# A change to a kernel

A Trainium2 kernel in Tile. Each change is traced through the code before it is run; then its result is given, and at the end why.

## The inputs

From the reference program:

~~~python
D_MODEL = 1024
BATCH = 1
SEQ = 256
DEPTH = 2
GRID_W = 64
CTX_LEN = 256
DN_HEADS = 4
DN_HEAD_DIM = 128
DN_WIDTH = DN_HEADS * DN_HEAD_DIM
DN_CONV = 3
DN_CHUNK = 64
SC_WIDTH = 512
SC_CONV = 3
NA_HEADS = 8
NA_HEAD_DIM = 64
NA_WIDTH = NA_HEADS * NA_HEAD_DIM
NA_WIN_R = 8
NA_WIN_C = 16
NA_QBLK_C = 16
NA_KBLK_C = 32
D_FF = 2816
FFN_CONV = 3
N_BRANCH = 3
ROPE_BASE = 10000.0
EPS = 1e-6
IN_SPLITS = (3 * DN_WIDTH, DN_WIDTH, 2 * DN_HEADS, 2 * DN_HEADS, 3 * SC_WIDTH, 3 * NA_WIDTH, N_BRANCH * D_MODEL)
N_IN = sum(IN_SPLITS)
kernel_name = 'hybrid_dit_gdn_shortconv_natten_convffn'
_drawn_inputs = setup_inputs
def setup_inputs(seed: int = 0) -> dict:
    key = jax.random.key(seed)
    ks = jax.random.split(key, 24)
    f32 = jnp.float32
    nrm = lambda k, shape, s: jax.random.normal(k, shape, f32) * s
    dt = jnp.exp(jax.random.uniform(ks[11], (DEPTH, 2, DN_HEADS), f32, math.log(1e-3), math.log(1e-1)))
    return {
        'x': nrm(ks[0], (BATCH, SEQ, D_MODEL), 1.0),
        'c': nrm(ks[1], (BATCH, D_MODEL), 1.0),
        'ctx': nrm(ks[2], (BATCH, CTX_LEN, D_MODEL), 1.0),
        'c_ctx': nrm(ks[3], (D_MODEL,), 1.0),
        'norm1_g': 1.0 + nrm(ks[4], (DEPTH, D_MODEL), 0.02),
        'norm2_g': 1.0 + nrm(ks[5], (DEPTH, D_MODEL), 0.02),
        'w_ada': nrm(ks[6], (DEPTH, D_MODEL, 6 * D_MODEL), 0.5 * D_MODEL ** -0.5),
        'b_ada': nrm(ks[7], (DEPTH, 6 * D_MODEL), 0.01),
        'w_in': nrm(ks[8], (DEPTH, D_MODEL, N_IN), D_MODEL ** -0.5),
        'dn_conv_w': nrm(ks[9], (DEPTH, DN_CONV, 3 * DN_WIDTH), DN_CONV ** -0.5),
        'dn_a_log': jnp.log(jax.random.uniform(ks[10], (DEPTH, 2, DN_HEADS), f32, 1.0, 16.0)),
        'dn_dt_bias': dt + jnp.log(-jnp.expm1(-dt)),
        'dn_norm_g': 1.0 + nrm(ks[12], (DEPTH, DN_HEAD_DIM), 0.02),
        'sc_conv_w': nrm(ks[13], (DEPTH, SC_CONV, SC_WIDTH), SC_CONV ** -0.5),
        'na_rpb': nrm(ks[14], (DEPTH, NA_HEADS, 2 * NA_WIN_R - 1, 2 * NA_WIN_C - 1), 0.1),
        'w_pa': nrm(ks[15], (DEPTH, DN_WIDTH, D_MODEL), DN_WIDTH ** -0.5),
        'w_pb': nrm(ks[16], (DEPTH, SC_WIDTH, D_MODEL), SC_WIDTH ** -0.5),
        'w_pc': nrm(ks[17], (DEPTH, NA_WIDTH, D_MODEL), NA_WIDTH ** -0.5),
        'w_o': nrm(ks[18], (DEPTH, D_MODEL, D_MODEL), D_MODEL ** -0.5),
        'w_up': nrm(ks[19], (DEPTH, D_MODEL, 2 * D_FF), D_MODEL ** -0.5),
        'ffn_conv_w': nrm(ks[20], (DEPTH, FFN_CONV, 2 * D_FF), FFN_CONV ** -0.5),
        'ffn_conv_b': nrm(ks[21], (DEPTH, 2 * D_FF), 0.01),
        'w_down': nrm(ks[22], (DEPTH, D_FF, D_MODEL), D_FF ** -0.5),
        'final_norm_g': 1.0 + nrm(ks[23], (D_MODEL,), 0.02),
    }
def setup_inputs(seed=0):
    import zlib
    import numpy as np
    out = dict(_drawn_inputs(seed))
    spreads = {}
    factors = {'norm1_g': 4.775,
     'norm2_g': 19.992,
     'b_ada': 3.095,
     'dn_norm_g': 63.229,
     'na_rpb': 200.0,
     'ffn_conv_b': 42.687,
     'final_norm_g': 22.92}
    for name, (base, spread) in spreads.items():
        noise = np.random.default_rng([zlib.crc32(name.encode()), seed]).standard_normal(out[name].shape)
        drawn = base * np.exp(spread * noise) if base else spread * noise
        out[name] = jnp.asarray(drawn.astype(out[name].dtype))
    for name, factor in factors.items():
        out[name] = (out[name] * factor).astype(out[name].dtype)
    return out
~~~

## The kernel

This version passes the check below. Parts that the changes do not touch are left out, as marked.

~~~python
from contextlib import ExitStack, nullcontext
import numpy as np
import concourse.bass as bass
import concourse.tile as tile
from concourse import mybir
from concourse._compat import with_exitstack
F32 = mybir.dt.float32
F32R = mybir.dt.float32r
AF = mybir.ActivationFunctionType
ALU = mybir.AluOpType
AX = mybir.AxisListType
PSUM = bass.MemoryType.PSUM
P = 128
D = 1024
KD = D // P
L = 2
T = 256
N2 = 2 * T
NH = 4
C = 64
NAH = 8
FT = 22
EPS = 1e-6
NEG = -1e30
_PAR = {}
_o = 0
for _n, _w in (("n1g", 8), ("n2g", 8), ("bada", 48), ("dnc", 36), ("scc", 12), ("fcw", 132), ("fcb", 44),
               ("dng", 1), ("dtb", 8), ("alog", 8), ("fng", 8)):
    _PAR[_n] = (_o, _o + _w)
    _o += _w
NPAR = _o
_CON = {}
_o = 0
for _n, _w in (("ident", 128), ("triS0", 128), ("triS1", 128), ("triI0", 128), ("triI1", 128), ("loc0", 64),
               ("loc1", 64), ("half", 2), ("sel", 32), ("one", 7), ("fold", 16), ("fold2", 8), ("cos", 256), ("sin", 256)):
    _CON[_n] = (_o, _o + _w)
    _o += _w
NCON = _o
TB = {"tmp": 3, "tg": 2}
WR, WS = 3, 4
YSP = (1, 0)
PRB = (3, 2)
NPX = 1
QW = (0, 0)
QX = 2
NT = (2, 2)
PINT = (1, 0)
TRK = (1, 1)
CUT = (((1, 1), (1, 1), (2, 1), (1, 2)), ((1, 1), (1, 1), (2, 2), (1, 1)))
GBK = (0,)
PRE = (12, 13, 14, 15, 20, 21)
ADS = (12, 7, 5)
ADH = 0
CTO, CTD = (2, 0), 1
NC0, NUP, HLE = 4, 2, 0
SQT, SQ0 = 4, 1
RQE, OTE, ATE, KDQ, KDC = (0, 0), 1, 0, 0, 0
BRO = (0, 1, 2)
SPIN = (0, 0)
FILL = ((3, 0, 0, 0), (0, 3, 2, 2))
AOF, AOE = 4, 0
UT = 0
QO = (0, 1)
LOE = ((0, 0, 3, 0), (4, 2, 3, 2))
PB = (3, 3, 2)
NQ, NK, NV, GK, GQ, GV, SCT, ZT, GT = 0, 4, 8, 12, 16, 20, 24, 36, 40
@with_exitstack
def trunk(ctx, tc, xin, cin, con, par, w_ad0, w_ada, w_in, w_ab, bias, w_p, w_o, w_up, w_dn, out, dbg=None):
    nc = tc.nc
    V, A, G, PE = nc.vector, nc.scalar, nc.gpsimd, nc.tensor
    RQ = [(V, G)[i] for i in RQE]
    st = ctx.enter_context(tc.tile_pool(name="st", bufs=1))
    wp = ctx.enter_context(tc.tile_pool(name="wp", bufs=2))
    pp = ctx.enter_context(tc.tile_pool(name="pp", bufs=PB[0], space=PSUM))
    pg = ctx.enter_context(tc.tile_pool(name="pg", bufs=PB[1], space=PSUM))
    pq = ctx.enter_context(tc.tile_pool(name="pq", bufs=PB[2], space=PSUM))
    cst = st.tile([P, NCON], F32, name="cst")
    G.dma_start(cst, con)
    pars = []
    for l in range(L):
        t = st.tile([P, NPAR], F32, name=f"par{l}")
        G.dma_start(t, par[l])
        pars.append(t)
    def K(name, a=None, b=None):
        s, e = _CON[name]
        return cst[:, s:e]
    ident = K("ident")
    halfc = K("half")
# ... lines 89 to 93 left out
    dummy = st.tile([P, 1], F32, name="dummy")
    epsc = st.tile([P, 1], F32, name="epsc")
    V.memset(epsc, EPS)
    nAs = [st.tile([P, 8], F32, name=f"nA{l}") for l in range(L)]
    def dump(name, ap):
        if dbg is not None and name in dbg:
            nc.sync.dma_start(dbg[name], ap)
    def tmp(name, tag="tmp"):
        return wp.tile([P, 512], F32, tag=tag, bufs=TB[tag], name=name)
    def pbank(name):
        return pp.tile([P, 512], F32, tag="pp", name=name)
    def gbank(name):
        return pg.tile([P, 512], F32, tag="pg", name=name)
    def abank(name):
        return pq.tile([P, 512], F32, tag="pq", name=name)
    def wraw(src, n, name):
        t = wp.tile([P, 1024], F32, tag="wraw", bufs=WR, name=name)
        nc.sync.dma_start(t[:, :n], src)
        return t[:, :n]
    def araw(src):
        t = wp.tile([P, 1024], F32, tag="araw", bufs=2, name="araw")
        nc.sync.dma_start(t, src)
        return t
    lo_n, lo_every, cuts = [0], [0], [(1, 1)]
    def wsplit(src, k, m=128, pool=None, bufs=WS, dst=None):
        raw = wraw(src.rearrange("p a b -> p (a b)"), k * m, "wr").rearrange("p (a b) -> p a b", b=m)
        pool = wp if pool is None else pool
        if dst is not None:
            hi, lo = dst
        else:
            hi = pool.tile([P, 8, 128], F32R, tag="whi", bufs=bufs, name="whi")[:, :k, :m]
            lo = pool.tile([P, 8, 128], F32R, tag="wlo", bufs=bufs, name="wlo")[:, :k, :m]
        lo_n[0] += 1
        E_ = G if lo_every[0] and lo_n[0] % lo_every[0] == 0 else V
        na, nb = cuts[0] if k == KD and m == P else (1, 1)
        for i in range(na):
            c = slice(i * k // na, (i + 1) * k // na)
            A.copy(hi[:, c], raw[:, c])
        for i in range(nb):
            c = slice(i * k // nb, (i + 1) * k // nb)
            E_.tensor_tensor(lo[:, c], raw[:, c], hi[:, c].bitcast(F32), ALU.subtract)
        return hi, lo
    def split(hi, lo, src):
        A.copy(hi, src)
        V.tensor_tensor(lo, src, hi.bitcast(F32), ALU.subtract)
    def mm3(ps, w, xh, xl, k, n, first, last):
        hi, lo = w
        for i in range(k):
            PE.matmul(ps, hi[:, i, :], xh[:, i, n], start=first and i == 0, stop=False)
            PE.matmul(ps, hi[:, i, :], xl[:, i, n], start=False, stop=False)
            mm = PE.matmul(ps, lo[:, i, :], xh[:, i, n], start=False, stop=last and i == k - 1)
        return mm
    ALLN, LAT = slice(0, N2), slice(T, N2)
    def left(name, l):
        return tc.tile_pool(name=f"{name}{l}", bufs=1, reuse_waits="tile")
    def right(name, l):
        return tc.tile_pool(name=f"{name}{l}", bufs=1, side="right", reuse_waits="tile")
    X0 = ExitStack()
    x = X0.enter_context(left("x0", 0)).tile([P, KD, N2], F32, name="x0")
    a0p = X0.enter_context(left("a0", 0))
    s0p = X0.enter_context(left("s0", 0))
    cc = st.tile([P, KD, 32], F32, name="cc")
    nc.sync.dma_start(cc, cin)
    A.activation(cc, cc, AF.Silu)
    mods = [st.tile([P, 2, 48], F32, name=f"mod{l}") for l in range(L)]
    def ada_first(q, pool):
        ps = abank("adaps")
        for k2 in range(4):
            r = pool.tile([P, 1024], F32, tag="a0", bufs=16, name="a0")
            nc.sync.dma_start(r, w_ad0[q, k2])
            for kk in range(2):
                k = 2 * k2 + kk
                for t in range(4):
                    c0 = kk * 512 + t * 128
                    PE.matmul(ps[32 * t : 32 * t + 32, :P], cc[:, k, :], r[:, c0 : c0 + P], start=k == 0, stop=k == KD - 1)
        yield
        row = tmp("adarow")
        kp = tc.keep_in_program_order
        kp(A.copy(row[:, :P], ps[:, :P]))
        pt = abank("adapt")
        kp(PE.matmul(pt[:, :8], row[:, :P], K("fold2"), start=True, stop=True))
        ptv = pt[:, :8].rearrange("p (a j i) -> p i a j", a=2, j=2)
        s0 = _PAR["bada"][0]
        part = lambda ap: ap.rearrange("p (a j) -> p a j", a=2)[:, :, 2 * q : 2 * q + 2]
        for i in range(2):
            kp(V.tensor_tensor(part(mods[0][:, i, 0:16]), ptv[:, i], part(pars[0][:, s0 : s0 + 16]), ALU.add))
        yield
    def ada_all():
        pairs = ((0, 1), (0, 2), (1, 0), (1, 1), (1, 2))
        steps = [(2 * (g - 1 if l == 0 else g + 2), k) for l, g in pairs for k in range(KD)]
        def load():
            if steps:
                g, k = steps.pop(0)
                return [araw(w_ada[g + a, k]) for a in range(2)]
        nxt = load()
        for l, g in pairs:
            ps = abank("adaps")
            for k in range(KD):
                yield
                for a in range(2):
                    for t in range(2):
                        c = 64 * a + 32 * t
                        PE.matmul(ps[c : c + 32, :], cc[:, k, :], nxt[a][:, t * 512 : t * 512 + 512], start=k == 0, stop=k == KD - 1)
                nxt = load()
            row = tmp("adarow")
            A.copy(row, ps)
            pt = abank("adapt")
            for b in range(4):
                PE.matmul(pt[:, 8 * b : 8 * b + 8], row[:, b * P : b * P + P], K("fold2"), start=True, stop=True)
            ptv = pt[:, :32].rearrange("p (b t i) -> p i t b", t=4, i=2)
            s0 = _PAR["bada"][0] + g * 16
            for i in range(2):
                V.tensor_tensor(mods[l][:, i, g * 16 : g * 16 + 16].rearrange("p (t b) -> p t b", b=4), ptv[:, i],
                                pars[l][:, s0 : s0 + 16].rearrange("p (t b) -> p t b", b=4), ALU.add)
        yield
    OTB = (pbank, gbank, abank)[OTE]
    ATC, KDE, NAX = (A.copy, V.tensor_copy, G.tensor_copy)[ATE], (V, G)[KDQ], 1
    KD2 = (A.copy, V.tensor_copy, G.tensor_copy)[KDC]
    ada_gen = ada_all()
    ada_at, ada_on = [0], []
    def ada_to(n):
        if not ada_on:
            ada_on.append(1)
            next(ada_gen)
        while ada_at[0] < n:
            next(ada_gen)
            ada_at[0] += 1
    st_n = [0]
    class Stat:
        def __init__(self, sa, n, cut=None):
            self.sa, self.n, self.w = sa, n, n.stop - n.start
            self.parts = [n]
            if cut is not None:
                m = (n.start + n.stop) // 2
                self.parts = [slice(m, n.stop), slice(n.start, m)]
            self.ps, self.sq = {}, {}
        def add(self, x, j, p=None):
            sa = self.sa
            t = self.n if p is None else self.parts[p]
            c = slice(t.start - self.n.start, t.stop - self.n.start)
            if j == 0:
                A.activation(sa[:, c], x[:, j, t], AF.Square)
                return
            if not p:
                self.sq[j] = tmp("sq")
            sq = self.sq[j]
            A.activation(sq[:, c], x[:, j, t], AF.Square)
            if j == (SQT if st_n[0] else SQ0):
                A.activation(dummy, sq[:, 0:1], AF.Sqrt)
            st_n[0] += j == KD - 1
            if j < KD - 1:
                V.tensor_tensor(sa[:, c], sa[:, c], sq[:, c], ALU.add)
            for q, m in enumerate(self.parts):
                if j < KD - 2 or p not in (None, q):
                    continue
                if j == KD - 2:
                    self.ps[q] = (gbank if q else abank)("stat")
                nt, b0 = (m.stop - m.start) // P, (m.start - self.n.start) // P
                for b in range(nt):
                    PE.matmul(self.ps[q][:, 0:nt], (sa, sq)[j - KD + 2][:, (b0 + b) * P : (b0 + b + 1) * P], one[:, 3 - b : 3 - b + nt],
                              start=j == KD - 2 and b == 0, stop=j == KD - 1 and b == nt - 1)
    def rstd_bc(stat, p):
        nt = (stat.parts[p].stop - stat.parts[p].start) // P
        sm = wp.tile([P, 16], F32, tag="nsm", bufs=1, name="nsm")
        A.activation(sm[:, 0:nt], stat.ps[p][:, 0:nt], AF.Sqrt, scale=1.0 / D, bias=epsc)
        V.reciprocal(sm[:, 4 : 4 + nt], sm[:, 0:nt])
        bank = gbank("nbc")
        for b in reversed(range(nt)):
            PE.transpose(bank[:, b * P : b * P + P], sm[:, 4 + b : 5 + b].to_broadcast([P, P]), ident)
        return bank
    class Norm:
        def __init__(self, stat, x, l, gname, sc_idx, sh_idx, hh, hl):
            self.stat, self.x, self.l, self.hh, self.hl = stat, x, l, hh, hl
            self.gs, self.sc, self.sh = _PAR[gname][0], sc_idx * 8, sh_idx * 8
            self.mc = wp.tile([P, 2, 8], F32, tag="mcol", bufs=2, name="mcol")
            self.bc, self.done = {}, 0
        def scales(self, j):
            for i in range(2):
                V.scalar_tensor_tensor(self.mc[:, i, j : j + 2], mods[self.l][:, i, self.sc + j : self.sc + j + 2], 1.0,
                                       pars[self.l][:, self.gs + j : self.gs + j + 2], ALU.add, ALU.mult)
        def rstd(self, p):
            self.bc[p] = rstd_bc(self.stat, p)
        def chunk(self, p, j):
            n, hx, x, hh, hl = self.stat.parts[p], tmp("hx"), self.x, self.hh, self.hl
            pieces = [n] if n.stop <= T or n.start >= T else [LAT, slice(0, T)]
            for tk in pieces:
                i = int(tk.start < T)
                a = slice(tk.start - n.start, tk.stop - n.start)
                hv = hx[:, a]
                sh = mods[self.l][:, i, self.sh + j : self.sh + j + 1]
                V.scalar_tensor_tensor(hv, x[:, j, tk], self.mc[:, i, j : j + 1], self.bc[p][:, a], ALU.mult, ALU.mult)
                A.activation(hh[:, j, tk], hv, AF.Identity, bias=sh)
                (G if HLE and j % HLE == 1 else V).scalar_tensor_tensor(hl[:, j, tk], hv, sh, hh[:, j, tk].bitcast(F32), ALU.add, ALU.subtract)
    def conv3(dst, ps, wc, nseg, b=None):
        pv = ps.rearrange("p (s t) -> p s t", t=T)[:, :nseg, :]
        if b is None:
            A.activation(dst, pv, AF.Copy, scale=wc(1))
        else:
            A.activation(dst, pv, AF.Identity, scale=wc(1), bias=b)
        V.scalar_tensor_tensor(dst[:, :, 1:T], pv[:, :, 0 : T - 1], wc(0), dst[:, :, 1:T], ALU.mult, ALU.add)
        V.scalar_tensor_tensor(dst[:, :, 0 : T - 1], pv[:, :, 1:T], wc(2), dst[:, :, 0 : T - 1], ALU.mult, ALU.add)
    def pcol(l, name, i):
        s, _ = _PAR[name]
        return pars[l][:, s + i : s + i + 1]
# ... lines 298 to 300 left out
    hh = hp.tile([P, KD, N2], F32R, name="hh")
    hl = hp.tile([P, KD, N2], F32R, name="hl")
    stat = Stat(a0p.tile([P, N2], F32, name="sa"), ALLN)
    for j in range(KD):
        stat.add(x, j)
    for l in range(L):
        last = l == L - 1
        NA_ = LAT if last else ALLN
        NW = NA_.stop - NA_.start
        N0 = NA_.start
        SQ = (1,) if last else (0, 1)
        ns = len(SQ)
        OW = slice(0, NW)
        pre = {}
        lo_every[0], cuts[0] = LOE[l][0], CUT[l][0]
        wab = tmp("wab", "tg")[:, : KD * 32].rearrange("p (a b) -> p a b", b=32).bitcast(F32R)
        adf = {}
        def before(q):
            if l == 0:
                if q == 0:
                    adf[0] = ada_first(0, a0p)
                    next(adf[0])
                next(adf[q])
                if q < 3:
                    adf[q + 1] = ada_first(q + 1, a0p)
                    next(adf[q + 1])
            if q == QW[l]:
                raw = wraw(w_ab[l].rearrange("p a b -> p (a b)"), KD * 16, "wr").rearrange("p (a b) -> p a b", b=16)
                A.copy(wab[:, :, 0:16], raw)
                V.tensor_tensor(wab[:, :, 16:32], raw, wab[:, :, 0:16].bitcast(F32), ALU.subtract)
                for i in range(NT[l]):
                    pre[GK + i] = wsplit(w_in[l, GK + i], KD)
            if q == QX and l == 0:
                for i in range(NT[l], NT[l] + NPX):
                    pre[PRE[i]] = wsplit(w_in[l, PRE[i]], KD, pool=s0p, bufs=NPX)
        first = {}
        def pin(mm, on):
            if on and PINT[l]:
                tc.keep_in_program_order(mm)
        ends = {}
        def ab_chunk(k, n):
            mms = [(hh, 32), (hl, 16)]
            for i, (x_, w) in enumerate(mms if k == 0 else mms[::-1]):
                mm = PE.matmul(first["ab"][:w, n], wab[:, k, :w], x_[:, k, n], start=k == 0 and w == 32, stop=k == KD - 1 and w == 32)
                pin(mm, i == 0)
            return mm
        def mm3_chunk(t, k, n):
            hi, lo = pre[t]
            for i, (a, b) in enumerate(((hi, hh), (hi, hl), (lo, hh))):
                mm = PE.matmul(first[t][:, n], a[:, k, :], b[:, k, n], start=k == 0 and i == 0, stop=k == KD - 1 and i == 2)
                pin(mm, i == 0)
            return mm
        def after(j, p, n):
            if j < 2 * QW[l]:
                return
            if not first:
                first["ab"] = pbank("pab")
# ... lines 358 to 360 left out
            if TRK[l]:
                todo = [(t, k) for k in range(0 if j == 2 * QW[l] else j, j + 1) for t in ts]
            else:
                todo = [(t, k) for t in ts for k in range(KD)] if j == KD - 1 else []
            for t, k in todo:
                with tc.issue_after(ends[t, p - 1].ins) if p and k == 0 else nullcontext():
                    ends[t, p] = ab_chunk(k, n) if t == "ab" else mm3_chunk(t, k, n)
            if l == 1 and p == len(stat.parts) - 1:
                ada_to(16 + sum(ADS[:2]) + (j + 1) * ADS[2] // KD)
        if l == 0:
            norm = Norm(stat, x, l, "n1g", 1, 0, hh, hl)
        for p, n in enumerate(stat.parts):
            norm.rstd(p) if p not in norm.bc else None
            for j in range(KD):
                if j % 2 == 0 and p == 0:
                    before(j // 2)
                    if j >= norm.done:
# ... lines 378 to 384 left out
        def proj(ti, n, name="prj", bank=pbank):
            if ti in first:
                return first.pop(ti)
            w = pre.pop(ti) if ti in pre else wsplit(w_in[l, ti], KD)
            ps = bank(name)
            mm3(ps[:, : n.stop - n.start], w, hh, hl, KD, n, True, True)
            return ps
        RX = ExitStack()
        rp = RX.enter_context(left("r", l))
        q_ = rp.tile([P, NH, NW], F32, name="q_")
        y_b = rp.tile([P, 4, NW], F32, name="y_b")
        ktok = rp.tile([P, 2, 2, NH, P], F32, name="ktok")
        KX = ExitStack()
        k_ = KX.enter_context(left("kx", l)).tile([P, NH, N2], F32, name="k_")
        GX = ExitStack()
        gv = GX.enter_context(left("gv", l))
        v_ = gv.tile([P, NH, N2], F32, name="v_")
        BX = ExitStack()
        gk = BX.enter_context(right("gk", l))
        SX = ExitStack()
        g1 = SX.enter_context(right("g1", l))
        vpr = g1.tile([P, 2, 2, NH, P], F32, name="vpr")
        cols = gk.tile([P, 736], F32, name="cols")
        oacc = gk.tile([P, ns, 2, NH, P], F32, name="oacc")
        attn = g1.tile([P, 2, ns, 2, NH, C], F32, name="attn")
        wts = [g1.tile([P, NH, P], F32, name=f"wt{o}") for o in range(2)]
        ats = [g1.tile([P, NH, P], F32, name=f"at{i}") for i in range(2)]
        for t in wts + ats:
            G.memset(t, 0.0)
        Tf = g1.tile([P, 2, 16, 32], F32, name="Tf")
        Zc = g1.tile([P, 16, 32], F32, name="Zc")
        co = [0]
        def col(n):
            v = cols[:, co[0] : co[0] + n]
            co[0] += n
            assert co[0] <= 736, co[0]
            return v
        def gproj(ti, dst, ci, n):
            for i in range(4):
                ps = proj(ti + i, n, bank=gbank if ti == GK and i in GBK else pbank)
                dv = dst[:, i].rearrange("p (s t) -> p s t", t=T)
                conv3(dv, ps, lambda tap: pcol(l, "dnc", tap * 12 + ci + i), dv.shape[1])
            A.activation(dst, dst, AF.Silu)
        def rope(xx, E_):
            for hv in range(2):
                hs_ = slice(2 * hv, 2 * hv + 2)
                r1 = tmp("r1", "tg").rearrange("p (h t) -> p h t", t=T)
                r2_ = tmp("r2", "tg").rearrange("p (h t) -> p h t", t=T)
                E_.tensor_tensor(r2_[0:64], xx[64:128, hs_], sinT[64:128].unsqueeze(1).to_broadcast([64, 2, T]), ALU.mult)
                E_.tensor_tensor(r2_[64:128], xx[0:64, hs_], sinT[0:64].unsqueeze(1).to_broadcast([64, 2, T]), ALU.mult)
                V.tensor_tensor(r1, xx[:, hs_], cosT.unsqueeze(1).to_broadcast([P, 2, T]), ALU.mult)
                V.tensor_tensor(xx[:, hs_], r1, r2_, ALU.add)
# ... lines 437 to 453 left out
        def paired(src, n):
            dst = col(8 * n)
            dv, sv = (ap.rearrange("p (x b h) -> p x b h", b=2, h=4) for ap in (dst, src))
            V.tensor_copy(dst[0:64], src[0:64])
            for b in range(2):
                V.tensor_copy(dv[64:128, :, b], sv[64:128, :, 1 - b])
            return dst
# ... lines 461 to 515 left out
        def ci_(o, s, b, h):
            return ((o * 2 + s) * 2 + b) * 4 + h
        PX = ExitStack()
        prx = PX.enter_context(right("prx", l))
        X = prx.tile([P, 2, 2, 2, NH, C], F32, name="X")
        E = prx.tile([P, 2, 2, 2, NH, C], F32, name="E")
        def gram(dst, si, s, p, rsrc, c0):
            pk = gbank("gram")
            t0 = s * T + p * P
            for h in range(NH):
                for hf in range(2):
                    a = 64 * hf
                    PE.matmul(pk[a : a + 64, h * 64 : (h + 1) * 64], k_[:, h, t0 + a : t0 + a + 64], rsrc[:, h, c0 + a : c0 + a + 64],
                              start=True, stop=True)
            gr = pk[:, :256].rearrange("p (h c) -> p h c", c=64)
            for o in range(2):
                V.tensor_tensor(dst[:, o, si, p], gr, E[:, o, s, p], ALU.mult)
# ... lines 533 to 563 left out
        Bk = wp.tile([P, 1024], F32, tag="araw", bufs=2, name="Bk").rearrange("p (a b) -> p a b", b=32)
        tm = prb.tile([P, 256], F32, name="tm")
        Tl = prb.tile([P, 2, 16, 32], F32, name="Tl")
        ax = wp.tile([P, 1024], F32, tag="araw", bufs=2, name="ax").rearrange("p (x m c) -> p x m c", x=2, c=32)
        Tt, Yc = ax[:, 0], ax[:, 1]
        XL = Tl
# ... lines 570 to 586 left out
        def totok(src, dst):
            for s in range(2):
                for p in range(2):
                    pt = gbank("tk")
                    for h in range(NH):
                        PE.transpose(pt[:, h * 128 : (h + 1) * 128], src[:, h, s * T + p * P : s * T + p * P + P], ident)
                    for hf in range(2):
                        rs = slice(64 * hf, 64 * hf + 64)
                        b = p if hf == 0 else 1 - p
                        A.copy(dst[rs, s, b].rearrange("p h d -> p (h d)"), pt[rs, :])
# ... lines 597 to 621 left out
        T_ = [Tf[:, 0], Tf[:, 1]]
        TT_ = [Tl[:, 0], Tt]
# ... lines 624 to 644 left out
            def fproj(ti):
                hi, lo = wsplit(w_in[l, ti], KD)
                ps = pbank("prj")
                for k in range(KD):
                    for i, (a, b) in enumerate(((hi, hh), (hi, hl), (lo, hh))):
                        mm = PE.matmul(ps[:, OW], a[:, k, :], b[:, k, NA_], start=k == 0 and i == 0, stop=k == KD - 1 and i == 2)
                        if in_scan[0]:
                            tc.keep_in_program_order(mm)
                        yield ps
# ... lines 654 to 669 left out
        def fill(n):
            for _ in range(n * FILL[l][3]):
                next(sc_gen, None)
        def mm(*a, **k):
            i_ = PE.matmul(*a, **k)
            if SPIN[l]:
                tc.keep_in_program_order(i_)
        def build(s, n):
# ... lines 678 to 694 left out
            if not (s == 1 and n == 3):
                kd = sc_.tile([P, NH, P], F32, tag="kd", bufs=2, name="kd")
                KDE.tensor_tensor(kd, ktok[:, s, b], esuf[:, c0 : c0 + 4].unsqueeze(2).to_broadcast([P, NH, P]), ALU.mult)
            return wt, atx, kd
        S = None
        built = build(0, 0)
        late = []
        def run_late():
            while late:
                late.pop(0)()
        for s in range(2):
            for n in range(4):
# ... lines 707 to 715 left out
                if not fin:
                    Sn = sc_.tile([P, NH, 2, P], F32, tag="S", bufs=2, name="S")
# ... lines 718 to 720 left out
                for hs, gs in grp:
# ... lines 722 to 730 left out
                    rr = sc_.tile([P, 2, P], F32, tag="rr", bufs=2, name="rr")
# ... lines 732 to 739 left out
                for (hs, gs), pa, rr in zip(grp, pas, rrs):
                    vn = sc_.tile([P, 2, P], F32, tag="vn", bufs=2, name="vn")
# ... lines 742 to 749 left out
                if want_o:
                    pos = []
                    for hs, gs in grp:
                        po = abank("po2")
                        pos.append(po)
                        if S is not None:
                            ot = oacc[:, si, b, gs] if n < 2 else sc_.tile([P, 2, P], F32, tag="ot", bufs=2, name="ot")
# ... lines 757 to 781 left out
                        def add_out(ov=ov, po=po, ot=ot, first=S is None, n=n):
                            pov = po[:, 256:].rearrange("p (h d) -> p h d", d=128)
                            if first:
                                V.tensor_copy(ov, pov)
                            else:
                                V.tensor_tensor(ov, ov, pov, ALU.add)
                                if n >= 2:
                                    G.tensor_tensor(ov, ov, ot, ALU.add)
# ... lines 790 to 792 left out
                if not fin:
                    S = Sn
# ... lines 795 to 833 left out
        MX = ExitStack()
        ys, yhl = {1: y_b, 0: y_a, 2: y_c}, {}
        def ysplit(br):
            for i in range(4):
                split(yhl[br][0][:, i], yhl[br][1][:, i], ys[br][:, i])
        if last:
            yp_ = MX.enter_context(right("yp", l))
            yt = lambda name, pool: pool.tile([P, 4, NW], F32R, name=name)
            yhl[1] = yt("yh1", yp_), yt("yl1", yp_)
            yhl[0] = yt("yh0", yp_), yt("yl0", yp_)
        with left("at", l) as at:
            for i in range(4):
# ... lines 846 to 849 left out
                bt = at.tile([P, 2, 6, 64], F32, tag="bt", bufs=1, name="bt")
                G.dma_start(bt.rearrange("p a b c -> p (a b c)"), bias[l, i])
                kk = at.tile([P, 2, N2], F32R, tag="kk", bufs=2, name="kk")
                kl = at.tile([P, N2], F32R, tag="kl", bufs=2, name="kl")
                qq = at.tile([P, 2, NW], F32R, tag="qq", bufs=2, name="qq")
                ps = proj(NK + i, ALLN)
                hb = [slice(0, 64), slice(64, 128)]
                for hs in range(2):
                    A.copy(kk[hb[hs], hs], ps[hb[hs]])
                for hs in range(2):
                    V.tensor_tensor(kl[hb[hs]], ps[hb[hs]], kk[hb[hs], hs].bitcast(F32), ALU.subtract)
                    KD2(kk[hb[1 - hs], hs], ps[hb[hs]])
                ps = proj(NQ + i, NA_)
                for hs in range(2):
                    A.activation(qq[hb[hs], hs], ps[hb[hs], :NW], AF.Copy, scale=0.125)
                for hs in range(2):
                    V.scalar_tensor_tensor(qq[hb[1 - hs], hs], ps[hb[hs], :NW], 0.125, qq[hb[hs], hs].bitcast(F32), ALU.mult, ALU.subtract)
                if i % 2 == 0:
                    vh = at.tile([P, 2, KD, P], F32R, tag="vh", bufs=1, name="vh")
                    vl = at.tile([P, 2, KD, P], F32R, tag="vl", bufs=1, name="vl")
                    vtok = wp.tile([P, 1024], F32, tag="araw", bufs=2, name="vtok").rearrange("p (a b) -> p a b", b=2 * P)
                    for a in range(2):
                        wsplit(w_in[l, NV + i + a], KD, dst=(vh[:, a], vl[:, a]))
                    for b in range(4):
                        ps = pbank("pv")
                        n = slice(b * P, b * P + P)
                        for k in range(KD):
                            PE.matmul(ps[:, : 2 * P], hh[:, k, n], vh[:, :, k, :], start=k == 0, stop=False)
                            PE.matmul(ps[:, : 2 * P], hl[:, k, n], vh[:, :, k, :], start=False, stop=False)
                            PE.matmul(ps[:, : 2 * P], hh[:, k, n], vl[:, :, k, :], start=False, stop=k == KD - 1)
                        A.copy(vtok[:, b], ps[:, : 2 * P])
                for si, s in enumerate(SQ):
                    nkt = 4 if s == 1 else 2
                    nk = nkt * P
                    po = abank("po")
                    for t in range(2):
                        for hs in range(2):
# ... lines 887 to 891 left out
                            pr = at.tile([P, 512], F32, tag="pr", bufs=PRB[l], name="pr")
                            sm = at.tile([P, 8], F32, tag="asm", bufs=4, name="asm")
                            V.tensor_reduce(sm[:, 0:1], pl[:, 0:T], AX.X, ALU.max)
                            if s == 1:
# ... lines 896 to 899 left out
                                V.tensor_scalar(sm[:, 2:3], sm[:, 0:1], sm[:, 1:2], -1.0, ALU.max, ALU.mult)
                                A.activation(pr[:, T:], pr[:, T:], AF.Exp, bias=sm[:, 2:3], accum_out=sm[:, 3:4])
                            else:
                                V.tensor_scalar(sm[:, 2:3], sm[:, 0:1], -1.0, None, ALU.mult)
                            A.activation(pr[:, :T], pl[:, :T], AF.Exp, bias=sm[:, 2:3], accum_out=sm[:, 4:5])
                            if s == 1:
                                V.tensor_tensor(sm[:, 4:5], sm[:, 3:4], sm[:, 4:5], ALU.add)
                            V.reciprocal(sm[:, 5:6], sm[:, 4:5])
                            V.tensor_scalar(pr[:, :nk], pr[:, :nk], sm[:, 5:6], None, ALU.mult)
                            ptp = abank("ptp")
                            for b in range(nkt):
                                PE.transpose(ptp[:, b * 128 : (b + 1) * 128], pr[:, b * 128 : (b + 1) * 128], ident)
                            pts = at.tile([P, 512], F32, tag="pts", bufs=2, name="pts")
                            A.copy(pts[:, :nk], ptp[:, :nk])
                            for b in range(nkt):
                                PE.matmul(po[rb, t * P : t * P + P], vtok[:, b, i % 2 * P + hs * 64 : i % 2 * P + hs * 64 + 64], pts[:, b * 128 : (b + 1) * 128],
                                          start=b == 0, stop=b == nkt - 1)
                    V.tensor_copy(y_c[:, i, si * T : (si + 1) * T], po[:, :T])
            dump(f"y_c{l}", y_c)
        lo_every[0], cuts[0] = LOE[l][3], CUT[l][3]
        ada_to(40 * l)
        KX.close()
        ylp = RX.enter_context(left("yl", l))
        if last:
            yhl[2] = yt("yh2", ylp), yt("yl2", ylp)
        else:
            yp_ = MX.enter_context(right("yp", l))
            for br in BRO:
                yhl[br] = tuple((ylp if br == 0 and n == "l" else yp_).tile([P, 4, NW], F32R, name=f"y{n}{br}") for n in "hl")
        mp = MX.enter_context(right("mg", l))
        mh = mp.tile([P, KD, NW], F32R, name="mh")
        ml = mp.tile([P, KD, NW], F32R, name="ml")
        for j in range(KD):
            acc = tmp("acc")
            for bi, br in enumerate(BRO):
                ps = proj(GT + 3 * j + br, NA_)
                gt = tmp("gt", "tg")[:, OW]
                A.activation(gt, ps[:, OW], AF.Sigmoid)
                w = wsplit(w_p[l, j, br], 4)
                if j == 0 and (not last or br == 2 or YSP[br] > 3):
                    ysplit(br)
                py = gbank("pyp")
                mm3(py[:, OW], w, yhl[br][0], yhl[br][1], 4, OW, True, True)
                if bi == 0:
                    V.tensor_tensor(acc[:, OW], py[:, OW], gt, ALU.mult)
                else:
                    V.tensor_tensor(gt, py[:, OW], gt, ALU.mult)
                    V.tensor_tensor(acc[:, OW], acc[:, OW], gt, ALU.add)
                if l == 0:
                    ada_to(min(16, max(0, (3 * j + bi + 1 - AOF) * 16 // (24 - AOF - AOE))))
            split(mh[:, j], ml[:, j], acc[:, OW])
        RX.close()
        if l == 0:
            x = ctx.enter_context(left("x", 0)).tile([P, KD, N2], F32, name="x")
            for j in range(KD):
                nc.sync.dma_start(x[:, j], xin[:, j])
        def residual(ps, j, gi, n):
            for tk in [n] if n.stop <= T or n.start >= T else [slice(0, T), LAT]:
                i = int(tk.start < T)
                V.scalar_tensor_tensor(x[:, j, tk], ps[:, tk.start - N0 : tk.stop - N0], mods[l][:, i, gi * 8 + j : gi * 8 + j + 1],
                                       x[:, j, tk], ALU.mult, ALU.add)
        def last_tiles(js, mms, gi, norm):
            banks = {j: pbank("pcut") for j in js}
            for p, n in enumerate(norm.stat.parts):
                with tc.issue_after(end.ins) if p else nullcontext():
                    for j in js:
                        end = mms(banks[j], j, n)
                for j in js:
                    residual(banks[j], j, gi, n)
                    norm.stat.add(x, j, p)
                norm.rstd(p)
                if p == 0:
                    for j in range(0, KD, 2):
                        norm.scales(j)
                    for j in range(NC0):
                        norm.chunk(0, j)
            norm.done = NC0
        SA = ExitStack()
        cut = CTO[l]
        stat = Stat(SA.enter_context(left("sa", l)).tile([P, NW], F32, name="sa"), NA_, cut or None)
# ... lines 980 to 995 left out
        with right("f", l) as fp:
            fh = fp.tile([P, FT, NW], F32R, name="fh")
            fl = fp.tile([P, FT, NW], F32R, name="fl")
            ups = {}
            def up(i, ab):
                w = wsplit(w_up[l, i, ab], KD)
                ps = pbank("pup") if ab == 0 else gbank("pup2")
                return w, ps
            for p, n in enumerate(stat.parts):
# ... lines 1005 to 1010 left out
                for t in ((0, 0), (0, 1), (1, 0), (1, 1))[:NUP]:
# ... lines 1012 to 1014 left out
                    with tc.issue_after(ups[t, 0].ins) if p else nullcontext():
                        ups[t, 0] = mm3(ps[:, n.start - N0 : n.stop - N0], w, hh, hl, KD, n, True, True)
            for i in range(FT):
                uv = []
                for ab in range(2):
                    if (i, ab) in ups:
                        ps = ups[i, ab][1]
                    else:
                        w, ps = up(i, ab)
                        mm3(ps[:, OW], w, hh, hl, KD, NA_, True, True)
                    u = fp.tile([P, NW], F32, tag="u", bufs=6, name="u") if l == 1 else tmp("u", "tg" if ab == UT else "tmp")
                    ti = ab * FT + i
                    conv3(u.rearrange("p (s t) -> p s t", t=T), ps, lambda tap: pcol(l, "fcw", tap * 44 + ti), ns, b=pcol(l, "fcb", ti))
                    uv.append(u)
                A.activation(uv[0], uv[0], AF.Silu)
                V.tensor_tensor(uv[0], uv[0], uv[1], ALU.mult)
                split(fh[:, i], fl[:, i], uv[0])
                if not last:
                    ada_to(16 + (i + 1) * ADS[0] // FT)
            cut = 0 if last else CTD
            stat = Stat((fp.tile([P, NW], F32, tag="u", bufs=6, name="sa") if l == 1 else tmp("sa", "tg")), NA_, cut or None)
            norm = None if last else Norm(stat, x, l + 1, "n1g", 1, 0, hh, hl)
            dks = ((0, 8), (8, 8), (16, 6))
            dsplit = lambda j: [wsplit(w_dn[l, j][:, k0 : k0 + kn], kn) for k0, kn in dks]
            def dmm(ps, j, n, w):
                nw = slice(n.start - N0, n.stop - N0)
                for (k0, kn), w in zip(dks, dsplit(j) if w is None else w):
                    mm = mm3(ps[:, nw], w, fh[:, k0 : k0 + kn], fl[:, k0 : k0 + kn], kn, nw, k0 == 0, k0 == 16)
                return mm
            for j in range(KD):
                if j == KD - 1 and cut:
                    ada_to(16 + ADS[0] + ADS[1])
                    w = dsplit(j)
                    last_tiles([j], lambda ps, j, n: dmm(ps, j, n, w), 5, norm)
                    break
                ps = pbank("pdn")
                for (k0, kn) in dks:
                    w = wsplit(w_dn[l, j][:, k0 : k0 + kn], kn)
                    mm3(ps[:, OW], w, fh[:, k0 : k0 + kn], fl[:, k0 : k0 + kn], kn, OW, k0 == 0, k0 == 16)
                if not last:
                    ada_to(16 + ADS[0] + min(ADS[1], (j + 1) * ADS[1] // (KD - ADH)))
                residual(ps, j, 5, NA_)
                stat.add(x, j)
                if last:
                    A.activation(x[:, j, LAT], x[:, j, LAT], AF.Copy, scale=pcol(0, "fng", j))
        dump(f"x{l}", x)
    bc = rstd_bc(stat, 0)
    for j in range(0, KD, 2):
        xv = x[:, j : j + 2, LAT]
        V.tensor_tensor(xv, xv, bc[:, :T].unsqueeze(1).to_broadcast([P, 2, T]), ALU.mult)
        nc.sync.dma_start(out[:, j : j + 2], xv)
def _consts():
    c = np.zeros((P, NCON), np.float32)
    def put(name, a):
        s, e = _CON[name]
        c[:, s:e] = a
# ... lines 1071 to 1076 left out
        before = i[:, None] < i[None, :]
        after = i[:, None] > i[None, :]
# ... lines 1079 to 1097 left out
def _prep(x, c, ctx, c_ctx, norm1_g, norm2_g, w_ada, b_ada, w_in, dn_conv_w, dn_a_log, dn_dt_bias, dn_norm_g, sc_conv_w,
# ... lines 1099 to 1111 left out
    par = np.zeros((L, P, NPAR), np.float32)
    def put(l, name, a):
        s, e = _PAR[name]
        par[l, :, s:e] = a
    for l in range(L):
        put(l, "n1g", f(norm1_g)[l].reshape(8, P).T)
        put(l, "n2g", f(norm2_g)[l].reshape(8, P).T)
        put(l, "bada", f(b_ada)[l].reshape(48, P).T)
        dn = f(dn_conv_w)[l][:, np.concatenate([qkv_cols["k"], qkv_cols["q"], qkv_cols["v"]])]
        put(l, "dnc", dn.reshape(36, P).T)
        put(l, "scc", f(sc_conv_w)[l].reshape(12, P).T)
        put(l, "fcw", f(ffn_conv_w)[l].reshape(132, P).T)
        put(l, "fcb", f(ffn_conv_b)[l].reshape(44, P).T)
        put(l, "dng", f(dn_norm_g)[l][:, None])
        for name, a in (("dtb", f(dn_dt_bias)[l]), ("alog", f(dn_a_log)[l])):
            put(l, name, np.concatenate([np.broadcast_to(a.reshape(1, 8), (64, 8)), np.broadcast_to(a[::-1].reshape(1, 8), (64, 8))], 0))
        put(l, "fng", f(final_norm_g).reshape(8, P).T)
    r["par"] = par
    wa = f(w_ada)
    r["w_ad0"] = wa[0, :, :2048].reshape(4, 2, P, 2, 4, 2, P).transpose(4, 0, 2, 1, 3, 5, 6).reshape(4, 4, P, 1024)
    wr = wa.reshape(L, KD, P, 6, 1024).transpose(0, 3, 1, 2, 4)
    r["w_ada"] = np.concatenate([wr[0, 2:], wr[1]], 0)
    wi = f(w_in)
    o_z, o_a, o_b, o_sc, o_na, o_g = 1536, 2048, 2056, 2064, 3600, 5136
    order = [o_na + np.arange(1536)]
    order += [qkv_cols["k"], qkv_cols["q"], qkv_cols["v"]]
    for i in range(4):
        b = np.arange(i * 128, (i + 1) * 128)
        order += [o_sc + 512 + b, o_sc + 1024 + b, o_sc + b]
    order.append(o_z + np.arange(512))
    for j in range(KD):
        b = np.arange(j * 128, (j + 1) * 128)
        order += [o_g + b, o_g + 1024 + b, o_g + 2048 + b]
    order = np.concatenate(order)
    tl = lambda w, k: w.reshape(L, k, P, -1, P).transpose(0, 3, 2, 1, 4)
    r["w_in"] = tl(wi[:, :, order], KD)
    r["w_ab"] = wi[:, :, o_a : o_a + 16].reshape(L, KD, P, 16).transpose(0, 2, 1, 3)
    r["w_p"] = np.stack([tl(f(w), 4) for w in (w_pa, w_pb, w_pc)], 2)
    r["w_o"] = tl(f(w_o), KD)
    r["w_up"] = tl(f(w_up), KD).reshape(L, 2, FT, P, KD, P).transpose(0, 2, 1, 3, 4, 5)
    r["w_dn"] = tl(f(w_down), FT)
    rl, cq = np.arange(P) // 64, np.arange(P) % 64
    slot, ck = np.arange(6), np.arange(64)
    dr_ = (slot[None, :] - 2 - rl[:, None]) + 7
    dc = ck[None, :] - cq[:, None] + 15
    cs = np.clip(cq - 8, 0, 48)
    ok = (ck[None, :] >= cs[:, None]) & (ck[None, :] < cs[:, None] + 16)
    g = f(na_rpb)[:, :, dr_[:, :, None], np.clip(dc, 0, 30)[:, None, :]]
    g = np.where(ok[None, None, :, None, :], g, np.float32(NEG))
    r["bias"] = g.reshape(L, 4, 2, P, 6, 64).transpose(0, 1, 3, 2, 4, 5).reshape(L, 4, P, -1)
    return {k: np.ascontiguousarray(v) for k, v in r.items()}
_ORDER = ["xin", "cin", "con", "par", "w_ad0", "w_ada", "w_in", "w_ab", "bias", "w_p", "w_o", "w_up", "w_dn"]
def kernel(**inputs):
    import concourse.bacc as _bacc
    from concourse.bass_utils import run_bass_kernel_spmd as _run
    arrays = _prep(**{k: np.asarray(v) for k, v in inputs.items()})
    nc = _bacc.Bacc("TRN2", target_bir_lowering=False, num_devices=1)
    args = [nc.dram_tensor(n, arrays[n].shape, F32, kind="ExternalInput").ap() for n in _ORDER]
    o = nc.dram_tensor("yout", (P, KD, T), F32, kind="ExternalOutput").ap()
    with tile.TileContext(nc) as tc:
        trunk(tc, *args, o)
    r = _run(nc, [{n: arrays[n] for n in _ORDER}], core_ids=[0])
    y = np.asarray(r.results[0]["yout"])
    return np.ascontiguousarray(y.transpose(2, 1, 0).reshape(1, T, D))
~~~

## The check

Each version is built for the chip and then run in the instruction-level simulator with its race detector on. The run must end, and the outputs must be finite and agree with the reference within bounds. A version can fail by a data race, a semaphore race, a deadlock, NaN or inf, wrong values, a read of memory that it has not written, or a refusal by the build. The simulator fills memory that was never written with NaN and refuses most reads of bytes that still belong to an earlier tile. Tile gives a tile its slot at its first write; tiles of one tag take their slots in the order in which the code first writes them, while other ready work may be reordered; a deadlock over slots is found when the kernel is built.

## Change 1, to the kernel above

~~~diff
--- before.py
+++ after.py
@@ -37,7 +37,7 @@
     _o += _w
 NCON = _o
 TB = {"tmp": 3, "tg": 2}
-WR, WS = 3, 4
+WR, WS = 3, 3
 YSP = (1, 0)
 PRB = (3, 2)
 NPX = 1
@@ -49,8 +49,7 @@
 CUT = (((1, 1), (1, 1), (2, 1), (1, 2)), ((1, 1), (1, 1), (2, 2), (1, 1)))
 GBK = (0,)
 PRE = (12, 13, 14, 15, 20, 21)
-ADS = (12, 7, 5)
-ADH = 0
+ADT = (8, 24, 16, 32)
 CTO, CTD = (2, 0), 1
 NC0, NUP, HLE = 4, 2, 0
 SQT, SQ0 = 4, 1
@@ -58,14 +57,13 @@
 BRO = (0, 1, 2)
 SPIN = (0, 0)
 FILL = ((3, 0, 0, 0), (0, 3, 2, 2))
-AOF, AOE = 4, 0
 UT = 0
 QO = (0, 1)
 LOE = ((0, 0, 3, 0), (4, 2, 3, 2))
 PB = (3, 3, 2)
 NQ, NK, NV, GK, GQ, GV, SCT, ZT, GT = 0, 4, 8, 12, 16, 20, 24, 36, 40
 @with_exitstack
-def trunk(ctx, tc, xin, cin, con, par, w_ad0, w_ada, w_in, w_ab, bias, w_p, w_o, w_up, w_dn, out, dbg=None):
+def trunk(ctx, tc, xin, cin, cbin, con, par, w_ad0, w_ada, w_in, w_ab, bias, w_p, w_o, w_up, w_dn, out, dbg=None):
     nc = tc.nc
     V, A, G, PE = nc.vector, nc.scalar, nc.gpsimd, nc.tensor
     RQ = [(V, G)[i] for i in RQE]
@@ -152,7 +150,7 @@
     x = X0.enter_context(left("x0", 0)).tile([P, KD, N2], F32, name="x0")
     a0p = X0.enter_context(left("a0", 0))
     s0p = X0.enter_context(left("s0", 0))
-    cc = st.tile([P, KD, 32], F32, name="cc")
+    cc = a0p.tile([P, KD, 32], F32, name="cc")
     nc.sync.dma_start(cc, cin)
     A.activation(cc, cc, AF.Silu)
     mods = [st.tile([P, 2, 48], F32, name=f"mod{l}") for l in range(L)]
@@ -178,33 +176,26 @@
         for i in range(2):
             kp(V.tensor_tensor(part(mods[0][:, i, 0:16]), ptv[:, i], part(pars[0][:, s0 : s0 + 16]), ALU.add))
         yield
+    cb = st.tile([P, 2, D], F32, name="cb")
+    macc = st.tile([P, 2, 8], F32, name="macc")
     def ada_all():
-        pairs = ((0, 1), (0, 2), (1, 0), (1, 1), (1, 2))
-        steps = [(2 * (g - 1 if l == 0 else g + 2), k) for l, g in pairs for k in range(KD)]
+        steps = [(l, a, b) for l in range(L) for a in range(0 if l else 2, 6) for b in range(8)]
+        todo = list(range(len(steps)))
         def load():
-            if steps:
-                g, k = steps.pop(0)
-                return [araw(w_ada[g + a, k]) for a in range(2)]
+            if todo:
+                return araw(w_ada[todo.pop(0)])
         nxt = load()
-        for l, g in pairs:
-            ps = abank("adaps")
-            for k in range(KD):
-                yield
-                for a in range(2):
-                    for t in range(2):
-                        c = 64 * a + 32 * t
-                        PE.matmul(ps[c : c + 32, :], cc[:, k, :], nxt[a][:, t * 512 : t * 512 + 512], start=k == 0, stop=k == KD - 1)
-                nxt = load()
-            row = tmp("adarow")
-            A.copy(row, ps)
-            pt = abank("adapt")
-            for b in range(4):
-                PE.matmul(pt[:, 8 * b : 8 * b + 8], row[:, b * P : b * P + P], K("fold2"), start=True, stop=True)
-            ptv = pt[:, :32].rearrange("p (b t i) -> p i t b", t=4, i=2)
-            s0 = _PAR["bada"][0] + g * 16
-            for i in range(2):
-                V.tensor_tensor(mods[l][:, i, g * 16 : g * 16 + 16].rearrange("p (t b) -> p t b", b=4), ptv[:, i],
-                                pars[l][:, s0 : s0 + 16].rearrange("p (t b) -> p t b", b=4), ALU.add)
+        for l, a, b in steps:
+            yield
+            for i in range(1 if l == L - 1 and a >= 2 else 2):
+                prod = tmp("aprod").bitcast(mybir.dt.bfloat16)
+                V.scalar_tensor_tensor(prod, nxt, 1.0, cb[:, i], ALU.mult, ALU.mult, accum_out=macc[:, i, b : b + 1])
+            nxt = load()
+            if b == 7:
+                n = 1 if l == L - 1 and a >= 2 else 2
+                s0 = _PAR["bada"][0] + a * 8
+                V.tensor_tensor(mods[l][:, :n, a * 8 : a * 8 + 8], macc[:, :n],
+                                pars[l][:, s0 : s0 + 8].unsqueeze(1).to_broadcast([P, n, 8]), ALU.add)
         yield
     OTB = (pbank, gbank, abank)[OTE]
     ATC, KDE, NAX = (A.copy, V.tensor_copy, G.tensor_copy)[ATE], (V, G)[KDQ], 1
@@ -321,6 +312,9 @@
                     adf[0] = ada_first(0, a0p)
                     next(adf[0])
                 next(adf[q])
+                if q == 3:
+                    nc.sync.dma_start(cb, cbin)
+                    A.activation(cb, cb, AF.Silu)
                 if q < 3:
                     adf[q + 1] = ada_first(q + 1, a0p)
                     next(adf[q + 1])
@@ -365,8 +359,6 @@
             for t, k in todo:
                 with tc.issue_after(ends[t, p - 1].ins) if p and k == 0 else nullcontext():
                     ends[t, p] = ab_chunk(k, n) if t == "ab" else mm3_chunk(t, k, n)
-            if l == 1 and p == len(stat.parts) - 1:
-                ada_to(16 + sum(ADS[:2]) + (j + 1) * ADS[2] // KD)
         if l == 0:
             norm = Norm(stat, x, l, "n1g", 1, 0, hh, hl)
         for p, n in enumerate(stat.parts):
@@ -864,6 +856,8 @@
                     A.activation(qq[hb[hs], hs], ps[hb[hs], :NW], AF.Copy, scale=0.125)
                 for hs in range(2):
                     V.scalar_tensor_tensor(qq[hb[1 - hs], hs], ps[hb[hs], :NW], 0.125, qq[hb[hs], hs].bitcast(F32), ALU.mult, ALU.subtract)
+                if l == 0:
+                    ada_to((i + 1) * ADT[0] // 4)
                 if i % 2 == 0:
                     vh = at.tile([P, 2, KD, P], F32R, tag="vh", bufs=1, name="vh")
                     vl = at.tile([P, 2, KD, P], F32R, tag="vl", bufs=1, name="vl")
@@ -917,7 +911,8 @@
                     V.tensor_copy(y_c[:, i, si * T : (si + 1) * T], po[:, :T])
             dump(f"y_c{l}", y_c)
         lo_every[0], cuts[0] = LOE[l][3], CUT[l][3]
-        ada_to(40 * l)
+        if l == 0:
+            ada_to(ADT[0])
         KX.close()
         ylp = RX.enter_context(left("yl", l))
         if last:
@@ -946,7 +941,7 @@
                     V.tensor_tensor(gt, py[:, OW], gt, ALU.mult)
                     V.tensor_tensor(acc[:, OW], acc[:, OW], gt, ALU.add)
                 if l == 0:
-                    ada_to(min(16, max(0, (3 * j + bi + 1 - AOF) * 16 // (24 - AOF - AOE))))
+                    ada_to(ADT[0] + (3 * j + bi + 1) * ADT[1] // 24)
             split(mh[:, j], ml[:, j], acc[:, OW])
         RX.close()
         if l == 0:
@@ -1030,7 +1025,7 @@
                 V.tensor_tensor(uv[0], uv[0], uv[1], ALU.mult)
                 split(fh[:, i], fl[:, i], uv[0])
                 if not last:
-                    ada_to(16 + (i + 1) * ADS[0] // FT)
+                    ada_to(sum(ADT[:2]) + (i + 1) * ADT[2] // FT)
             cut = 0 if last else CTD
             stat = Stat((fp.tile([P, NW], F32, tag="u", bufs=6, name="sa") if l == 1 else tmp("sa", "tg")), NA_, cut or None)
             norm = None if last else Norm(stat, x, l + 1, "n1g", 1, 0, hh, hl)
@@ -1043,7 +1038,7 @@
                 return mm
             for j in range(KD):
                 if j == KD - 1 and cut:
-                    ada_to(16 + ADS[0] + ADS[1])
+                    ada_to(sum(ADT))
                     w = dsplit(j)
                     last_tiles([j], lambda ps, j, n: dmm(ps, j, n, w), 5, norm)
                     break
@@ -1052,7 +1047,7 @@
                     w = wsplit(w_dn[l, j][:, k0 : k0 + kn], kn)
                     mm3(ps[:, OW], w, fh[:, k0 : k0 + kn], fl[:, k0 : k0 + kn], kn, OW, k0 == 0, k0 == 16)
                 if not last:
-                    ada_to(16 + ADS[0] + min(ADS[1], (j + 1) * ADS[1] // (KD - ADH)))
+                    ada_to(sum(ADT[:3]) + (j + 1) * ADT[3] // KD)
                 residual(ps, j, 5, NA_)
                 stat.add(x, j)
                 if last:
@@ -1129,8 +1124,9 @@
     r["par"] = par
     wa = f(w_ada)
     r["w_ad0"] = wa[0, :, :2048].reshape(4, 2, P, 2, 4, 2, P).transpose(4, 0, 2, 1, 3, 5, 6).reshape(4, 4, P, 1024)
-    wr = wa.reshape(L, KD, P, 6, 1024).transpose(0, 3, 1, 2, 4)
-    r["w_ada"] = np.concatenate([wr[0, 2:], wr[1]], 0)
+    wr = wa.reshape(L, D, 48, P).transpose(0, 2, 3, 1)
+    r["w_ada"] = np.concatenate([wr[0, 16:], wr[1]], 0)
+    r["cbin"] = np.broadcast_to(np.stack([f(c)[0], f(c_ctx)]), (P, 2, D))
     wi = f(w_in)
     o_z, o_a, o_b, o_sc, o_na, o_g = 1536, 2048, 2056, 2064, 3600, 5136
     order = [o_na + np.arange(1536)]
@@ -1160,7 +1156,7 @@
     g = np.where(ok[None, None, :, None, :], g, np.float32(NEG))
     r["bias"] = g.reshape(L, 4, 2, P, 6, 64).transpose(0, 1, 3, 2, 4, 5).reshape(L, 4, P, -1)
     return {k: np.ascontiguousarray(v) for k, v in r.items()}
-_ORDER = ["xin", "cin", "con", "par", "w_ad0", "w_ada", "w_in", "w_ab", "bias", "w_p", "w_o", "w_up", "w_dn"]
+_ORDER = ["xin", "cin", "cbin", "con", "par", "w_ad0", "w_ada", "w_in", "w_ab", "bias", "w_p", "w_o", "w_up", "w_dn"]
 def kernel(**inputs):
     import concourse.bacc as _bacc
     from concourse.bass_utils import run_bass_kernel_spmd as _run
~~~

### Trace

1. The diff, hunk by hunk.
 - `WR, WS = 3, 3`: tags `whi` and `wlo` drop from 4 slots to 3.
 - `ADT = (8, 24, 16, 32)` replaces `ADS` and `ADH`; `AOF, AOE` are removed.
 - `trunk` gains `cbin`.
 - `cc` moves from `st` to `a0p`.
 - New `st` tiles `cb` [P,2,1024] and `macc` [P,2,8]. `ada_all` now uses vector multiply with `accum_out`, one `araw` tile per step, and `tmp("aprod")` as bf16.
 - `before`, q == 3: DMA into `cb`, then Silu.
 - `after`: the l == 1 `ada_to` is removed.
 - The attention loop gains an `ada_to` for l == 0; `ada_to(40 * l)` becomes `ada_to(ADT[0])` for l == 0.
 - Merge, up and down loops get new `ada_to` counts.
 - `_prep`: `w_ada` re-laid out, `cbin` added; `_ORDER` extended.

2. Weight slots at 3. `before` at q == 0 holds `pre[GK + i]` for `NT` = 2, leaving one slot for other splits; the l == 0 extra goes into `s0p`. The up section holds `NUP` = 2. `dsplit(j)` in the last down tile holds exactly three pairs over two parts, and `last_tiles` asks for no further weight until its matmuls are issued. Each of these holders fits in 3.

3. `cc` in `a0p`. Its remaining reader is `ada_first`, `PE.matmul(... cc[:, k, :] ...)`, whose `r` tiles are in the same pool. The old late reader in `ada_all` is gone, so no printed read outlives the pool.

4. Space. `st` gains 8192 + 64 bytes and loses 1024; `wp` loses one `whi` and one `wlo` slot, 4096 each, 8192 in all. With `cc` in `a0p` the opening phase grows by about 64 bytes and later phases shrink by about 960. Growth is negligible and the full total cannot be formed from printed lines.

5. `cb` and its writer. `nc.sync.dma_start(cb, cbin)` and `A.activation(cb, cb, AF.Silu)` are traced in l == 0's norm, before attention. The first reader is the first `ada_to(2)` in attention. `_ORDER` puts `cbin` between `cin` and `con`, as the signature does, and its shape (128, 2, 1024) equals the tile's. Index 0 is `c`, index 1 `c_ctx`; `i = int(tk.start < T)` makes 1 the context half. These agree.

6. Weight layout. `wa.reshape(L, D, 48, P).transpose(0, 2, 3, 1)` gives [l, 48, P, D]; tile a*8+b holds columns (a*8+b)*128 + p with the contraction along the free axis. l = 0 starts at 16, giving 32 tiles, and l = 1 gives 48: 80 in total. `steps` has 4*8 + 6*8 = 80 in the same order. `bada` uses the same `reshape(48, P).T` columns.

7. Generator counts. The starting `next` loads tile 0 and stops before step 0. Each later `next` consumes one tile, so the 80th ends at the final `yield`; `sum(ADT)` = 80, with no exhaustion. After attention 8 steps: l0 a = 2, the first gate. After merge 32: all of l0. After up 48: l1 a = 0, 1. Before the last down tile 80. The l1 first norm's `scales` and `chunk` in `last_tiles` come after `ada_to(sum(ADT))`.

8. Can `araw` lock up? At i = 0, tiles 0 and 1 are consumed and tile 2 is held in `nxt`; `vtok` takes the other slot. At i = 1, tile 2 is consumed before load 3, so 3 reuses its slot while `vtok` lives; likewise for 4. At i = 2, steps 4 and 5 run with tile 6 left, and the second `vtok` needs the slot freed by the first, whose readers ended at i = 1. At i = 3 the loads cycle again. `Bk` and `ax` of l = 0 precede the first load, and by l = 1 `todo` is empty. No cycle arises.

9. Operands of the new multiply. `prod` is 512 fp32 words seen as 1024 bf16 elements, matching `nxt` [P,1024] and `cb[:, i]`. All are SBUF on the Vector engine with fp32 internal compute, and the accumulator target `macc` is fp32. Only the discarded product is bf16. The Trainium skill says an accumulating op writes its accumulator as a second instruction; the consumer of `macc` reads through a tracked tile, so Tile orders it. `aprod` has no reader, so its three-slot tag keeps moving even while `acc` holds one slot.

10. `macc` reuse. At b == 7, `V.tensor_tensor(mods[l][:, :n, ...], macc[:, :n], ...)` reads all eight columns, written for b = 0..7, before the next a overwrites column 0. With n = 1 only row 0 is read and written. This closes for `macc`.

11. What does n = 1 leave in `mods`? For l = 1 and a = 2..5, both `range(1 if l == L - 1 and a >= 2 else 2)` and `n = 1 ...` skip i = 1. So `mods[1][:, 1, 16:48]` gets no write. The old code wrote `mods[l][:, i, ...]` for both i and all five pairs, so the whole tile was filled. Does any reader touch those columns? `residual` in l = 1 uses `NA_ = LAT`, start T, so i = 0. `chunk` with LAT also takes i = 0.

12. `Norm.scales` is different: `for i in range(2): V.scalar_tensor_tensor(self.mc[:, i, j : j + 2], mods[self.l][:, i, self.sc + j : self.sc + j + 2], 1.0, ...)`. It has no test on the layer. The second norm of l = 1 is constructed in left-out lines, but `chunk` reads `self.mc` and the only printed writer is `scales`. With modulation groups 0 and 1 belonging to norm1, the second norm's scale group is at least 2; six groups with gates 2 and 5 leave it in 3..4. At j = 0, i = 1 the operand is therefore two columns of `mods[1][:, 1, 24:40]`, which nothing wrote.

13. Could earlier bytes cover them? `mods` sits in `st`, `bufs=1`, allocated for the whole kernel, and the only writers are `ada_first` (layer 0, columns 0:16) and `ada_all`. No memset of `mods` is printed. The simulator's fill there is NaN, so the read meets never-written bytes. l = 1's second norm never reads `mc[:, 1]` in `chunk`, so it would not reach the output; the read itself is the fault.

14. Remaining hunks. The removed `ada_to` in `after` and `ada_to(40 * l)` only served work now finished in l = 0. Dropping the old projection matmuls frees `abank` use and leaves no consumer waiting on them.

15. Weighing. Layout, counts, slots and ordering close. The certain fault is the unwritten context half of layer 1's later modulation, read by `scales` for both halves on any schedule. It shows as a read of memory never written; a NaN report at the same instruction is the nearest alternative. The forecast is a failure at that read in layer 1's second norm.

Verdict before the run: it reads memory that it has not written, or goes out of bounds (chance of passing: 8 in 100).

### Result

The version read memory that it had not written, or went out of bounds.

~~~text
RuntimeError: Attempt to read data for sbuf tensor mod1_95 (id: 16) accessed memory that's uninitialized
~~~

## Trying a fix

Steps 11 to 13 found it: `mod1` in `mod1_95 (id: 16)` is `mods[1]`, whose unwritten context row `Norm.scales` reads. The suffix and id are not columns. Limiting `scales` to the latent row when its `stat` starts at `T` keeps the omitted context work.

~~~diff
--- before.py
+++ after.py
@@ -260,5 +260,5 @@
             self.bc, self.done = {}, 0
         def scales(self, j):
-            for i in range(2):
+            for i in range(1 if self.stat.n.start >= T else 2):
                 V.scalar_tensor_tensor(self.mc[:, i, j : j + 2], mods[self.l][:, i, self.sc + j : self.sc + j + 2], 1.0,
                                        pars[self.l][:, self.gs + j : self.gs + j + 2], ALU.add, ALU.mult)
~~~

Layer 1's second norm covers `LAT`, so `scales` makes only row 0, the row that `chunk` and `residual` use there. Norms over `ALLN` keep both rows, all written. No tile, slot or count is added. The remaining risk is an error that the stop hid: the numerical accuracy of the accumulated products, a race at the end, or a context read in a left-out line. A pass is likely. Chance of passing: 86 in 100.

The patched version passed the check.

The run confirms that the read of unwritten memory is gone and that the outputs stay within bounds; the patched version was not run on a chip. The patch cures the fault, adds no order and gives up no part of the change: columns 16:48 of layer 1's context row stay uncomputed, and `scales` no longer reads them. The forecast's "Layer 1's second norm covers `LAT`" rests partly on the left-out construction of that norm, though its `Stat` over `NA_` is printed. No other printed place needs mending.

## Why change 1 failed

The deciding rule comes from the check: a version can fail by a read of unwritten memory even where its result is discarded. Before the change, `ada_all` wrote both rows for all five pairs, which protected the same loop.

On a chip the arithmetic would use stale bytes, but the result goes only to `mc[:, 1]`, and `chunk` under `LAT` takes i = 0. By the printed code only the checker objects (not run).

The trace in hindsight. The forecast was right, and by the real cause: step 11 found the unwritten columns 16:48 of the context row, and step 12 the reader in `scales`.

Recounted: 32 + 48 = 80 steps against 8 + 24 + 16 + 32 = 80; the opening phase grows by 64 bytes and later ones shrink by 960; tile 6 is left after i = 2. The deciding steps 11, 12 and 13 hold.

Step 12 rested on left-out lines for the scale group of the second norm; the runs agree with it but do not show the columns. The pass of the patched version, which changes only `scales`, settles in the check the doubts over the `araw` slots, three weight slots, the bf16 product and the `cb` order.

To carry over. When a change stops computing part of a tile because its consumers do not need it, check every intermediate reader of that tile, including loops that prepare values which are then discarded.
